# A change to a kernel

A Trainium2 kernel in Tile. Each change is traced through the code before it is run; then its result is given, and at the end why.

## The inputs

From the reference program:

~~~python
D_MODEL = 1024
BATCH = 1
SEQ = 512
DEPTH = 1
CHUNK = 64
CONV_W = 4
EPS = 1e-6
DN_HEADS = 4
DN_DK = 128
DN_DV = 128
DN_QK = DN_HEADS * DN_DK
DN_V = DN_HEADS * DN_DV
DN_CONV_CH = 2 * DN_QK + DN_V
ML_HEADS = 4
ML_DK = 64
ML_DV = 128
ML_QK = ML_HEADS * ML_DK
ML_V = ML_HEADS * ML_DV
D_MIX = DN_V + ML_V
OFF_DN_QKV = 0
OFF_DN_Z = OFF_DN_QKV + DN_CONV_CH
OFF_DN_B = OFF_DN_Z + DN_V
OFF_DN_A = OFF_DN_B + DN_HEADS
OFF_ML_QK = OFF_DN_A + DN_HEADS
OFF_ML_V = OFF_ML_QK + 2 * ML_QK
OFF_ML_O = OFF_ML_V + ML_V
OFF_ML_I = OFF_ML_O + ML_V
OFF_ML_F = OFF_ML_I + ML_HEADS
D_IN = OFF_ML_F + ML_HEADS
N_EXPERTS = 32
TOP_K = 4
D_FF = D_MODEL
SWIGLU_LIMIT = 7.0
SWIGLU_ALPHA = 1.702
MOE_BLOCK = 256
kernel_name = 'hymba_gdn_mlstm_moe_adaln_block'
~~~

The reference program's inputs, by name, type and shape:

~~~text
x: float32 [1, 512, 1024]
c: float32 [1, 1024]
w_ada: float32 [1, 1024, 6144]
b_ada: float32 [1, 6144]
norm_mix: float32 [1, 1024]
w_in: float32 [1, 1024, 3600]
dn_conv: float32 [1, 4, 1536]
dn_a_log: float32 [1, 4]
dn_dt_bias: float32 [1, 4]
dn_norm: float32 [1, 128]
ml_conv: float32 [1, 4, 512]
ml_i_bias: float32 [1, 4]
ml_f_bias: float32 [1, 4]
ml_norm: float32 [1, 512]
w_out: float32 [1, 1024, 1024]
norm_ffn: float32 [1, 1024]
w_router: float32 [1, 1024, 32]
b_router: float32 [1, 32]
w_gate_up: float32 [1, 32, 1024, 2048]
b_gate_up: float32 [1, 32, 2048]
w_down: float32 [1, 32, 1024, 1024]
b_down: float32 [1, 32, 1024]
w_ada_final: float32 [1024, 2048]
b_ada_final: float32 [2048]
norm_final: float32 [1024]
~~~

## The kernel

This version passes the check below. Parts that the changes do not touch are left out, as marked.

~~~python
import math
from contextlib import ExitStack
import concourse.bass as bass
import concourse.tile as tile
from concourse import mybir
F32 = mybir.dt.float32
F32R = mybir.dt.float32r
I32 = mybir.dt.int32
AF = mybir.ActivationFunctionType
ALU = mybir.AluOpType
ET = mybir.EngineType
AX = mybir.AxisListType
PSUM = bass.MemoryType.PSUM
DRAM = bass.MemoryType.DRAM
BIG = 1e30
EPS = 1e-6
# ... lines 17 to 26 stand in the diff
    return bass.AP(tensor=ap.tensor, offset=ap.offset + off, ap=pat)
def chain(*its):
    for i in its:
        yield from i
class Base:
    def __init__(s, ctx, tc, I, out):
        s.ctx, s.tc, s.nc, s.I, s.out = ctx, tc, tc.nc, I, out
        s.live = 0
# ... lines 35 to 44 left out
        s.reserve = 0
    def pause(s, n):
        for _ in range(n):
# ... lines 48 to 50 left out
    def slot(s, shape, dt=F32, name="slot"):
        s.live += 1
        assert s.live <= NSLOT, (name, s.live)
        s.note("+")
        return s.big.tile(shape, dt, name=name, tag="slot")
    def free(s, n=1):
        s.live -= n
        s.note("-")
    def t2(s, shape, dt=F32, name="t2"):
        return s.wk.tile(shape, dt, name=name, tag="t2")
# ... lines 61 to 64 left out
    def sm(s, shape, dt=F32, name="sm"):
        return s.smp.tile(shape, dt, name=name, tag="s%d" % (4 * math.prod(shape[1:])))
# ... lines 67 to 74 left out
    def fill(s, room=0):
        while s.live < NSLOT - room - s.reserve and s.pending and (s.ordered or s.pending[0][0][0] not in ("gu", "wd") or s.pending[0][0][1] == 0):
            s._load()
# ... lines 78 to 86 left out
    def get(s, key):
        while key not in s.ready:
            s.note("g")
            s._load()
        return s.ready.pop(key)
    def rsqrt(s, y, x, n):
        v = s.nc.vector
        ti = s.sm([128, n], I32, name="rsi")
        hs = s.sm([128, n], name="rsh")
        t = s.sm([128, n], name="rst")
        v.tensor_scalar(ti, x.bitcast(I32), 1, None, op0=ALU.logical_shift_right)
        v.tensor_scalar(y.bitcast(I32), ti, -1.0, 1597463007.0, op0=ALU.mult, op1=ALU.add)
        v.tensor_scalar(hs, x, -0.5, None, op0=ALU.mult)
        for _ in range(3):
            if n == 1:
                v.scalar_tensor_tensor(t, y, hs, y, op0=ALU.mult, op1=ALU.mult)
            else:
                v.tensor_mul(t, y, y)
                v.tensor_mul(t, t, hs)
            v.scalar_tensor_tensor(y, t, 1.5, y, op0=ALU.add, op1=ALU.mult)
    def setup(s):
        nc, tc, I, ctx = s.nc, s.tc, s.I, s.ctx
        s.cst = ctx.enter_context(tc.tile_pool(name="cst", bufs=1))
        s.fcx = ExitStack()
        s.smp = ctx.enter_context(tc.tile_pool(name="smp", bufs=7))
        s.big = ctx.enter_context(tc.tile_pool(name="big", bufs=NSLOT))
        s.drp = ctx.enter_context(tc.tile_pool(name="drp", bufs=1, space=DRAM))
        s.wk = s.fcx.enter_context(tc.tile_pool(name="wk", bufs=WK))
        s.fc = s.fcx.enter_context(tc.tile_pool(name="fc", bufs=1))
# ... lines 116 to 132 left out
        g.iota(jp, pattern=[[1, 128]], base=0, channel_multiplier=-1)
        pc = c.tile([128, 1], I32, name="pc")
        g.iota(pc, pattern=[[0, 1]], base=0, channel_multiplier=1)
        q4 = s.sm([128, 4], I32, name="q4")
        g.iota(q4, pattern=[[-32, 4]], base=0, channel_multiplier=1)
        b8 = c.tile([128, 8], I32, name="b8")
        g.iota(b8, pattern=[[-16, 8]], base=0, channel_multiplier=1)
        f16 = s.t2([128, 4, 16], I32, name="f16")
        g.iota(f16, pattern=[[1, 4], [0, 16]], base=0, channel_multiplier=0)
        io = s.cst.tile([128, 128], F32, name="io")
        g.iota(io, pattern=[[1, 128]], base=0, channel_multiplier=0, allow_small_or_imprecise_dtypes=True)
        s.io = io
# ... lines 145 to 160 left out
        small.append((s.dnw, dram(I["dn_norm"], 0, [[0, 128], [1, 128]])))
        s.mlw = c.tile([128, 512], F32, name="mlw")
        small.append((s.mlw, dram(I["ml_norm"], 0, [[0, 128], [1, 512]])))
        s.wr = c.tile([128, 8, 32], F32, name="wr")
        s.br = c.tile([1, 32], F32, name="br")
        small.append((s.wr, dram(I["w_router"], 0, [[32, 128], [128 * 32, 8], [1, 32]])))
        small.append((s.br, I["b_router"]))
        s.small = small
        s.pump()
        def cmp(shape, src, val, op, name, dt=F32, op1=None, v1=None, eng=v):
            t = (s.cst if name in ("ident", "Us") else c).tile(shape, dt, name=name)
# ... lines 172 to 174 left out
        s.ident = cmp([128, 128], jp, 0.0, ALU.is_equal, "ident")
        s.U = cmp([128, 128], jp, 0.0, ALU.is_ge, "U")
        s.Us = cmp([128, 128], jp, 0.0, ALU.is_gt, "Us")
        s.M1 = cmp([128, 128], jp, 0.0, ALU.is_lt, "M1", op1=ALU.mult, v1=BIG)
        s.M2 = cmp([128, 128], jp, 0.0, ALU.is_ge, "M2", op1=ALU.mult, v1=BIG)
        qb = s.sm([128, 4], name="bmt")
        v.tensor_scalar(qb, q4, 0.0, None, op0=ALU.is_ge)
        qc = s.sm([128, 4], name="bmt")
        v.tensor_scalar(qc, q4, 32.0, None, op0=ALU.is_lt)
        v.tensor_mul(qb, qb, qc)
        t = c.tile([128, 1], I32, name="pm")
        v.tensor_scalar(t, pc, 31, None, op0=ALU.bitwise_and)
        pmf = s.cst.tile([128, 1], F32, name="pmf")
        v.tensor_copy(pmf, t)
        s.pmf = pmf
# ... lines 190 to 196 stand in the diff
            n = len(range(lo, hi, st))
            g.iota(s.rp[:, lo:hi:st], pattern=[[d, n]], base=o, channel_multiplier=0, allow_small_or_imprecise_dtypes=True)
        s.tokc = s.cst.tile([128, 4], F32, name="tokc")
        g.iota(s.tokc, pattern=[[-128, 4]], base=4096, channel_multiplier=-1, allow_small_or_imprecise_dtypes=True)
        tq = s.sm([128, 1], I32, name="tq")
        v.tensor_scalar(tq, pc, 5, None, op0=ALU.logical_shift_right)
        s.qoff = s.cst.tile([128, 1], F32, name="qoff")
        v.tensor_copy(s.qoff, tq)
        v.tensor_scalar(s.qoff, s.qoff, 512.0, 4096.0, op0=ALU.mult, op1=ALU.add)
        tb = s.t2([8, 128], I32, name="tb")
        g.iota(tb, pattern=[[1, 4], [0, 32]], base=4, channel_multiplier=-1)
        v.tensor_scalar(tb, tb, 3, None, op0=ALU.bitwise_and)
        s.B8 = s.cst.tile([8, 128], F32R, name="B8")
        v.tensor_scalar(s.B8, tb, 0.0, None, op0=ALU.is_equal)
        s.SELg = cmp([128, 16], io[:, 0:16], pmf, ALU.is_equal, "SELg")
        t = c.tile([128, 1], I32, name="pb")
# ... lines 213 to 215 left out
        s.off16 = cmp([128, 4, 16], f16, pbf, ALU.is_equal, "off16", op1=ALU.mult, v1=-1.0)
        v.tensor_scalar(s.off16, s.off16, 1.0, None, op0=ALU.add)
        s.blk = c.tile([128, 8], F32, name="blk")
        v.tensor_scalar(s.blk, b8, 0.0, None, op0=ALU.is_ge)
# ... lines 220 to 224 left out
        s.one = s.cst.tile([128, 128], F32, name="one")
# ... lines 226 to 247 left out
        s.yd = s.drp.tile([ROWA[32], 1024], F32, name="yd")
        s.bgD = s.drp.tile([8, 32, 512], F32, name="bgD")
# ... lines 250 to 266 left out
        v, sc = nc.vector, nc.scalar
# ... lines 268 to 278 left out
    def ada_mm(s, gi, kk):
# ... lines 280 to 287 left out
        if kk == 7:
# ... lines 289 to 298 left out
            if gi:
                s.R[gi] = s.drp.tile([128, 512], F32, name=f"Rd{gi}")
                nc.gpsimd.dma_start(s.R[gi], t)
    def head(s):
        nc = s.nc
        v, sc, te = nc.vector, nc.scalar, nc.tensor
        ss = s.fc.tile([128, 4], F32, name="ssx")
        rs = s.fc.tile([128, 4], F32, name="rsx")
# ... lines 307 to 330 left out
        W, P = [s.unit_prep(UNITS[0], (v, nc.gpsimd))], []
# ... lines 332 to 365 left out
        W[0] = None
# ... lines 367 to 370 left out
        W[1] = None
# ... lines 372 to 380 left out
        v, sc, te = nc.vector, nc.scalar, nc.tensor
# ... lines 382 to 400 left out
        for kk in (2 * q, 2 * q + 1):
# ... lines 402 to 409 left out
        v, te = nc.vector, nc.tensor
        gps = s.b1([128, 512], name="gps")
        for kk in (0, 2, 4, 6, 1, 3, 5, 7):
# ... lines 413 to 427 left out
        v, sc = nc.vector, nc.scalar
# ... lines 429 to 442 left out
        sc.activation(e, e, AF.Exp, scale=-1.0)
# ... lines 444 to 459 left out
        nc.tensor.matmul(p, s.U, s.gl, start=True, stop=True)
# ... lines 461 to 469 left out
    def split(s, w, parts, engs=None):
# ... lines 471 to 477 left out
    def unit_prep(s, u, engs=None):
        return s.split(s.get(("win", u)), (slice(0, 4), slice(4, 8)), engs)
    def background(s):
        nc = s.nc
        te = nc.tensor
        adaq = [(g, k) for g in (1, 2, 3) for k in range(8)]
        W = {}
        W[2], W[3] = s.W0, s.W1
# ... lines 486 to 534 left out
        for _ in range(n):
            next(s.bg, None)
            s.pump()
    def late(s, name, shape):
# ... lines 539 to 545 left out
        v, sc = nc.vector, nc.scalar
# ... lines 547 to 557 left out
        sc.activation(a, p, AF.Copy, scale=w[3])
# ... lines 559 to 581 left out
        v, sc = nc.vector, nc.scalar
# ... lines 583 to 590 left out
        sc.activation(th, p, AF.Tanh, scale=0.5)
# ... lines 592 to 601 left out
UNITS = ["k0", "k1", "v0", "v1", "q0", "q1", "mq0", "mk0", "mv0", "mv1", "z0", "z1", "o0", "o1"]
# ... lines 603 to 605 left out
class Mixer(Base):
    def rownorm(s, kind, out, scale):
        yield from s.pause(2 if kind == "q" else 1)
        nc = s.nc
        v, sc, te = nc.vector, nc.scalar, nc.tensor
# ... lines 611 to 617 left out
        ss = s.t2([128, 512], name="ssr")
# ... lines 619 to 641 left out
    def dn_A(s, b):
        nc = s.nc
        v, sc, te = nc.vector, nc.scalar, nc.tensor
# ... lines 645 to 651 left out
        E = s.t2([128, 4, 128], name="E")
# ... lines 653 to 656 left out
        sc.activation(E, E, AF.Exp, scale=-1.0)
# ... lines 658 to 668 left out
    def dn_inv16(s):
# ... lines 670 to 678 left out
        W, W2 = s.t2([128, 2, 16, 16], name="inv"), s.t2([128, 2, 16, 16], name="inv")
# ... lines 680 to 709 left out
    def dn_inv(s, g):
        nc = s.nc
        v, sc, te = nc.vector, nc.scalar, nc.tensor
# ... lines 713 to 720 left out
        def of(t):
# ... lines 722 to 750 left out
        pw = s.b1([128, 8, 64], name="pi")
# ... lines 752 to 754 left out
        W = s.t2([128, 8, 64], name="iW")
        sc.copy(W[0:64], pw[0:64])
        yield
        pw = s.b1([128, 8, 64], name="pi")
# ... lines 759 to 765 left out
        v, te = nc.vector, nc.tensor
# ... lines 767 to 774 left out
        v, sc, te = nc.vector, nc.scalar, nc.tensor
# ... lines 776 to 793 left out
        s.last = b == 3
# ... lines 795 to 837 left out
        v, sc, te = nc.vector, nc.scalar, nc.tensor
# ... lines 839 to 870 left out
        sc.activation(s.em, s.em, AF.Exp, scale=-1.0)
# ... lines 872 to 879 left out
    def ml_P(s, h):
        nc = s.nc
        v, sc, te = nc.vector, nc.scalar, nc.tensor
# ... lines 883 to 886 left out
        E = s.t2([128, 4, 128], name="mE")
# ... lines 888 to 893 left out
        sc.activation(E, E, AF.Exp, scale=-1.0)
# ... lines 895 to 917 left out
        assert all(u in s.done for u in units), (units, s.done)
        while s.later:
            s.catch_up()
    def ml_step(s, b):
        nc = s.nc
        v, sc, te = nc.vector, nc.scalar, nc.tensor
# ... lines 924 to 930 left out
        P = [s.b1([128, 2, 256], name="pnum") for _ in range(2)]
# ... lines 932 to 985 left out
    def tail_rows(s):
        nc = s.nc
        s.B1 = s.slot([128, 2, 1024], name="B1")
# ... lines 989 to 996 left out
        def scale2():
            for n in range(2):
                ns = slice(512 * n, 512 * n + 512)
# ... lines 1000 to 1015 left out
    def mix_T(s, b):
        nc = s.nc
        Y = []
# ... lines 1019 to 1029 left out
    def mix_first(s, Y, mid):
        te = s.nc.tensor
        P = [s.b2([128, 512], name="pmx") for _ in range(2)]
# ... lines 1033 to 1043 left out
    def mix_mm(s, n, Y, mid=None):
        te = s.nc.tensor
        ns = slice(512 * n, 512 * n + 512)
        p = s.b2([128, 512], name="pmx")
        for kk in range(8):
            yh, yl = Y[kk // 4][0][:, kk % 4, :], Y[kk // 4][1][:, kk % 4, :]
            wh, wl = s.wo[kk][0][:, ns], s.wo[kk][1][:, ns]
# ... lines 1051 to 1056 left out
    def mix_add(s, b, n, p, ms):
        v = s.nc.vector
        ns = slice(512 * n, 512 * n + 512)
# ... lines 1060 to 1063 left out
    def norm2(s, ms):
        rs = s.sm([128, 1], name="rs2")
        ss = s.sm([128, 1], name="ss2")
# ... lines 1067 to 1073 left out
        v, te = nc.vector, nc.tensor
# ... lines 1075 to 1088 left out
        for kk in range(8):
# ... lines 1090 to 1097 left out
        for kk in range(4):
# ... lines 1099 to 1105 left out
        for kk in range(8):
# ... lines 1107 to 1115 left out
        v, te = nc.vector, nc.tensor
        lg, m8, sel = s.lg[:, b, :], s.m8[:, b, :], s.sel[:, b, :]
        v.tensor_reduce(lg, p.rearrange("p (j e) -> p e j", j=4), axis=AX.X, op=ALU.add)
        v.scalar_tensor_tensor(lg, lg, rs, s.cv, op0=ALU.mult, op1=ALU.add)
# ... lines 1120 to 1127 left out
        v.tensor_reduce(nd, e4, axis=AX.X, op=ALU.add)
# ... lines 1129 to 1139 left out
    def h2_rows(s, b, rs, h2, n, eng):
# ... lines 1141 to 1143 left out
        ns = slice(512 * n, 512 * n + 512)
# ... lines 1145 to 1155 left out
        for _ in steps:
            s.tick(n)
    def front(s):
        nc, I = s.nc, s.I
        v, sc = nc.vector, nc.scalar
        s.setup()
        c = s.fc
        with s.tc.tile_pool(name="psf", bufs=1, space=PSUM) as ps:
# ... lines 1164 to 1200 left out
            Y = s.mix_T(0)
            scale2 = s.tail_rows()
            s.load_x()
            s.xd = s.drp.tile([512, 1024], F32, name="xd").rearrange("(b p) d -> p b d", p=128)
# ... lines 1205 to 1209 left out
            for b in range(4):
# ... lines 1211 to 1230 left out
                if b < 3:
                    Y = Y1
# ... lines 1233 to 1238 left out
                rs = s.norm2(ms)
# ... lines 1240 to 1263 left out
    its = list(its)
    while its:
        its = [i for i in its if next(i, s_end) is not s_end]
# ... lines 1267 to 1269 left out
class Block(Mixer):
    def scratch(s):
        sc = s.slot([128, 2048], name="sc")
# ... lines 1273 to 1275 left out
        s.ca, s.cb, s.pw = (sc[:, 128 * i:128 * i + 128].rearrange("p (b e) -> p b e", e=32) for i in range(3))
# ... lines 1277 to 1290 left out
    def lists(s):
# ... lines 1292 to 1299 left out
        s.idx = s.cst.tile([128, 6, 32], I32, name="idx")
        pos = s.sm([128, 4], name="pos0")
        nc.vector.scalar_tensor_tensor(pos, s.ex[:, :, 0], 1.0, s.sel[:, :, 0], op0=ALU.add, op1=ALU.mult)
        P = s.t2([128, 4, 128], name="P")
# ... lines 1304 to 1312 left out
    def rounds(s, a, b):
        v = s.nc.vector
        for r in range(a, b):
            t = s.L[:, 8 * r:8 * r + 8]
            v.max(t, s.keyT)
            if r < 23:
                v.match_replace(s.keyT, t, s.keyT, 0.0)
    def index(s, u, p):
        for q in range(4):
            s.nc.tensor.matmul(p[32 * q:32 * q + 32, 0:32], s.L[:, 32 * u:32 * u + 32], s.pm2, start=True, stop=True)
        s.nc.vector.tensor_scalar(s.idx[:, u], p[:, 0:32], -1.0, s.qoff, op0=ALU.mult, op1=ALU.add)
    def routing(s):
        nc, c = s.nc, s.cst
        v, sc, te = nc.vector, nc.scalar, nc.tensor
# ... lines 1327 to 1352 left out
        s.aT = s.B2[:, 1].rearrange("p (e u k t) -> p e u k t", e=2, u=2, k=8)
        s.xT = s.B1[:, 0].rearrange("p (e u k t) -> p e u k t", e=2, u=2, k=8)
        s.xTx = s.B1[:, 1].rearrange("p (u k t) -> p u k t", u=4, k=8)
        s.aTx = s.h2s.rearrange("p e (u k t) -> p e u k t", u=4, k=8)
# ... lines 1357 to 1360 left out
    def gather(s, dst, idx):
        s.nc.gpsimd.indirect_dma_start(dst, None, s.xd4.rearrange("q t c -> (q t) c"),
                                       bass.IndirectOffsetOnAxis(ap=idx, axis=0),
                                       bounds_check=2047, oob_is_err=False)
    def permute(s, out, x, p, xT):
        te = s.nc.tensor
# ... lines 1367 to 1371 left out
    def weights(s):
        nc, c = s.nc, s.mc
        v = nc.vector
        B = [128, 4, 32]
        cum = s.t2(B, name="cum")
        v.scalar_tensor_tensor(cum, s.ex, 1.0, s.sel, op0=ALU.add, op1=ALU.mult)
        s.pos = c.tile(B, F32, name="pos")
# ... lines 1379 to 1386 left out
        v.tensor_reduce(z, s.ex, axis=AX.X, op=ALU.add)
# ... lines 1388 to 1393 left out
        v.tensor_copy(s.pw, p)
        yield
        cf, cx = s.sm([128, 32], name="cf"), s.sm([128, 32], name="cx")
        R = s.place
        v.tensor_copy(cf, s.cnt)
        v.tensor_sub(cx, cf, R[:, 1])
        v.tensor_scalar(cx, cx, 0.0, None, op0=ALU.max)
        s.mx = c.tile([1, 1], I32, name="mx")
        v.tensor_reduce(s.mx, cx[0:1], axis=AX.X, op=ALU.max)
# ... lines 1403 to 1407 left out
        sel, row = s.sel, s.ex
        v.tensor_scalar(sel, s.pos, 0.0, None, op0=ALU.is_ge)
        def rows(i):
            return R[:, i].unsqueeze(1).to_broadcast(B)
        v.tensor_sub(cf, s.cx[:, 1], R[:, 4])
        v.tensor_add(row, s.pos, rows(2))
        v.tensor_tensor(s.lg, s.pos, rows(0), op=ALU.is_ge)
        v.tensor_mul(s.lg, s.lg, rows(3))
        v.tensor_add(row, row, s.lg)
        v.tensor_tensor(s.lg, s.pos, rows(1), op=ALU.is_ge)
        v.tensor_mul(s.lg, s.lg, cf.unsqueeze(1).to_broadcast(B))
        v.tensor_add(row, row, s.lg)
# ... lines 1420 to 1425 stand in the diff
            v.tensor_scalar(s.cb, s.ca, k + 1.0, None, op0=ALU.is_equal)
            v.tensor_mul(s.lg, s.cb, row)
            v.tensor_reduce(rid[:, :, k], s.lg, axis=AX.X, op=ALU.add)
            v.tensor_mul(s.cb, s.cb, s.pw)
            v.tensor_reduce(s.wk4[:, :, k], s.cb, axis=AX.X, op=ALU.add)
            if k % 2:
                yield
        s.rid = c.tile([128, 4, 4], I32, name="rid")
        v.tensor_copy(s.rid, rid)
        s.free()
        s.fill()
    def place_rows(s):
        g = s.nc.gpsimd
        s.place = s.mc.tile([128, 5, 32], F32, name="place")
        for e, (su, mu) in enumerate(UNITS_OF):
            b = ROWB[e] - 32 * su
            for i, n in enumerate((32 * su, 32 * mu, ROWA[e], b - ROWA[e], b + 32 * mu)):
                g.memset(s.place[:, i, e:e + 1], float(n))
    def moe_weights(s):
        gu, wd = s.I["w_gate_up"], s.I["w_down"]
        s.reg = {}
        def up(n, kk):
            return lambda: gu[0, bass.ds(s.expert(n), 1), 128 * kk:128 * kk + 128, :].rearrange("o p c -> (o p) c")
        def down(n, k):
            return lambda: wd[0, bass.ds(s.expert(n), 1), 256 * k:256 * k + 256, :].rearrange(
                "o (a p) c -> (o p) a c", a=2)
        def load_up(n):
            for kk in range(8):
                s.pending.append((("gu", n, kk), [128, 2048], up(n, kk)))
        def load_down(n):
            for k in range(4):
                s.pending.append((("wd", n, k), [128, 2, 1024], down(n, k)))
# ... lines 1458 to 1467 stand in the diff
        if n not in s.reg:
            while len(s.reg) > 2:
                del s.reg[min(s.reg)]
            s.reg[n] = s.nc.sync.value_load(s.perm[0:1, n:n + 1], min_val=0, max_val=31)
        return s.reg[n]
    def load_bias(s, n):
        t = s.bp.tile([8, 512], F32R, name="bias")
        e = s.nc.gpsimd.value_load(s.perm[0:1, n:n + 1], min_val=0, max_val=31) if n else 0
        s.nc.gpsimd.dma_start(t.bitcast(F32), s.bgD[:, bass.ds(e, 1), :].rearrange("j o c -> j (o c)"))
        return t
    def add_bias(s, U, bias):
        s.nc.tensor.matmul(U, s.B8, bias, start=True, stop=False)
    def up32(s, W, x, U, kk):
        w = W.rearrange("p (a j c) -> p a j c", j=4, c=32)
        for j in range(4):
            s.nc.tensor.matmul(U[32 * j:32 * j + 32, :], x[:, kk, :], w[:, :, j, :], start=False, stop=kk == 7)
    def act(s, U, n, aT):
# ... lines 1485 to 1487 left out
        v.tensor_scalar(g, U[:, :, 0:256], 7.0, None, op0=ALU.min)
        nc.scalar.activation(sg, g, AF.Sigmoid, scale=1.702)
        v.tensor_scalar(up, U[:, :, 256:512], 7.0, -7.0, op0=ALU.min, op1=ALU.max)
        v.tensor_mul(sg, sg, g)
        v.scalar_tensor_tensor(up, up, 1.0, sg, op0=ALU.add, op1=ALU.mult)
        v.transpose(aT.rearrange("p u k t -> p (u k t)"), up.rearrange("p u c -> p (u c)"))
    def act_all(s, U, E, n, a, ax):
        s.act(U[:, 0:min(n, 2)], min(n, 2), a[:, 0:min(n, 2)])
        if n > 2:
            s.act(E[:, 0:n - 2], n - 2, ax[:, 0:n - 2])
    def down32(s, W, a, y, kt, start):
        for j in range(4):
            s.nc.tensor.matmul(y[32 * j:32 * j + 32, :], a[:, kt, :], W[:, kt % 2, 256 * j:256 * j + 256],
                               start=start, stop=kt == 7)
    def scaled(s, y, t):
        s.nc.vector.tensor_mul(t, y, s.g2j)
# ... lines 1504 to 1506 left out
    def count(s, e, engs):
        return s.nc.values_load(s.cnt[0:1, e:e + 1], engines=engs, min_val=0, max_val=512,
                                skip_runtime_bounds_check_because="a count of 512 tokens")
# ... lines 1510 to 1526 left out
    def up(s, e, mid=None):
        nc = s.nc
        su, mu = UNITS_OF[e]
        U = s.u([128, 2, 512], "U")
        E = s.e([128, 4, 512], "E") if mu > 2 else None
# ... lines 1532 to 1534 left out
        bias = s.bias.pop(e)
# ... lines 1536 to 1540 left out
        if e == 0:
            W = [s.get(("gu", 0, kk)) for kk in range(4)]
# ... lines 1543 to 1552 left out
            s.act_all(U, E, 4, a, ax)
            return
        if mu == su:
            for kk in range(8):
                w = s.get(("gu", e, kk))
                for u in range(su):
                    s.up32(w, xs[u], outs[u], kk)
                done()
            s.act_all(U, E, su, a, ax)
            return
        for k0 in (0, 4):
            W = {kk: s.get(("gu", e, kk)) for kk in range(k0, k0 + 4)}
            for kk in W:
                for u in range(su):
                    s.up32(W[kk], xs[u], outs[u], kk)
            if k0:
                s.act_all(U, E, su, a, ax)
            def step(u):
                if k0 == 0:
                    s.add_bias(outs[u], bias)
                for kk in W:
                    s.up32(W[kk], xs[u], outs[u], kk)
                if k0:
                    t = a[:, u:u + 1] if u < 2 else ax[:, u - 2:u - 1]
                    s.act((U[:, u:u + 1] if u < 2 else E[:, u - 2:u - 1]), 1, t)
# ... lines 1578 to 1583 stand in the diff
        W = []
        for u0 in range(0, su, 2):
            us = range(u0, min(u0 + 2, su))
            ys = [s.y([128, 256], "y") for u in us]
            for kt in range(8):
                if kt % 2 == 0 and u0 == 0:
                    W.append(s.get(("wd", e, kt // 2)))
                for u in us:
                    s.down32(W[kt // 2], at[u], ys[u - u0], kt, kt == 0)
                if kt % 2 and us.stop == mu:
                    W[kt // 2] = None
                    s.free()
                    s.fill()
            t = s.yp.tile([128, 2, 256], F32, name="ys")[:, 0:len(us)]
            for u in us:
                s.scaled(ys[u - u0], t[:, u - u0])
            r = ROWA[e] + 32 * u0
            s.send(t, s.yd[r:r + 32 * len(us)])
        if mu > su:
            ym = s.yp.tile([128, 2, 256], F32, name="ym", bufs=1)
            def step(u):
                y = s.y([128, 256], "y")
                for kt in range(8):
                    s.down32(W[kt // 2], at[u], y, kt, kt == 0)
                s.scaled(y, ym[:, u - su])
            s.more(e, step)
            del W
            s.free(4)
            s.fill()
            def rows(u):
                r = ROWB[e] + 32 * (u - su)
                s.send(ym[:, u - su:u - su + 1], s.yd[r:r + 32])
            s.more(e, rows, s.count(e, [ET.Pool]))
    def moe(s):
        nc = s.nc
        engs = [ET.PE, ET.Activation, ET.DVE]
        s.bias, s.c = {}, {}
        todo = s.weights()
        s.bias[0] = s.load_bias(0)
        s.turn(0)
        nc.vector.transpose(s.xTx[:, 0:2].rearrange("p u k t -> p (u k t)"), s.XG[:, 1].rearrange("p u c -> p (u c)"))
        s.rounds(2, 8)
        def mid():
            for u in range(2):
# ... lines 1628 to 1634 stand in the diff
                r = slice(32 * j, 32 * j + 32)
                g.tensor_copy(s.g2j[r], s.B2[r, 1, 256 * j:256 * j + 256])
# ... lines 1637 to 1687 stand in the diff
            with tc.For_i(0, 32, 1):
                oh = s.sm([128, 32], name="oh")
                ie = s.sm([1, 3], I32, name="ie")
                pos = s.sm([128, 4], name="posc")
                t = s.t2([128, 4, 32], name="oht")
                r = s.sm([128, 1], name="ohr")
                v.tensor_scalar(oh, s.io[:, 0:32], cur, None, op0=ALU.is_equal)
                def at(x):
                    v.tensor_mul(t[:, 0], x, oh)
                    v.tensor_reduce(r, t[:, 0], axis=AX.X, op=ALU.add)
                v.tensor_mul(t, s.pos, oh.unsqueeze(1).to_broadcast([128, 4, 32]))
                v.tensor_reduce(pos, t, axis=AX.X, op=ALU.add)
                at(s.place[:, 1])
                v.tensor_scalar(pos, pos, r, None, op0=ALU.subtract)
                for i in range(2):
                    at(s.cx[:, i])
                    v.tensor_copy(ie[:, 2 * i:2 * i + 1], r[0:1])
                v.tensor_copy(t[0:1, 1], s.perm)
                v.tensor_mul(t[0:1, 0], t[0:1, 1], oh[0:1])
                v.tensor_reduce(r[0:1], t[0:1, 0], axis=AX.X, op=ALU.add)
# ... lines 1708 to 1714 stand in the diff
                        P = s.t2([128, 4, 128], name="P")
                        for b in range(4):
                            v.tensor_scalar(P[:, b], s.io, 128.0 * g, pos[:, b:b + 1], op0=ALU.add, op1=ALU.is_equal)
                        p = s.y([128, 4], "y")
                        for u in range(4):
                            for b in range(4):
                                for q in range(4):
                                    te.matmul(p[32 * q:32 * q + 32, u:u + 1], P[:, b, 32 * u:32 * u + 32], s.tokc[:, b:b + 1],
                                              start=b == 0, stop=b == 3)
                        ix = s.sm([128, 4], I32, name="ix")
                        v.tensor_scalar(ix, p, -1.0, s.qoff, op0=ALU.mult, op1=ALU.add)
                        for u in range(4):
                            nc.gpsimd.indirect_dma_start(s.XGx[:, u], None, s.xd4.rearrange("q t c -> (q t) c"),
                                                         bass.IndirectOffsetOnAxis(ap=ix[:, u:u + 1], axis=0),
# ... lines 1729 to 1766 stand in the diff
            t = s.slot([128, 2, 1024], name="x")
            s.nc.sync.dma_start(t, s.xd[:, 2 * a:2 * a + 2])
            s.x += [t[:, 0], t[:, 1]]
    def bdown(s):
        nc = s.nc
        p = s.y([128, 4, 128], "y")
        for b in range(4):
            nc.tensor.transpose(p[0:32, b, :], s.w[:, b, :], s.ident)
        s.wT = s.mc.tile([32, 4, 128], F32, name="wT")
        nc.scalar.copy(s.wT, p[0:32])
        t = s.slot([32, 2, 1024], name="bd")
        nc.sync.dma_start(t[:, 0], s.I["b_down"][0] if len(s.I["b_down"].shape) == 3 else s.I["b_down"])
        nc.sync.dma_start(t[:, 1].rearrange("p (j n) -> p j n", j=2), dram(s.R[2], 64 * 512, [[0, 32], [32 * 512, 2], [1, 512]]))
        nc.gpsimd.tensor_mul(t[:, 0], t[:, 0], t[:, 1])
        s.bd = t[:, 0]
    def bias_down(s):
        for b in range(4):
            for n in range(2):
                ns = slice(512 * n, 512 * n + 512)
# ... lines 1786 to 1827 stand in the diff
        s.fcx.close()
        with tc.tile_pool(name="psm", bufs=1, space=PSUM) as ps:
            s.u = lambda sh, n: ps.tile(sh, F32, name=n, tag="u", bufs=1)
            s.e = lambda sh, n: ps.tile(sh, F32, name=n, tag="e", bufs=1)
            s.y = lambda sh, n: ps.tile(sh, F32, name=n, tag="y", bufs=2)
            with tc.tile_pool(name="wkm", bufs=3) as s.wk, tc.tile_pool(name="mc", bufs=1) as s.mc, \
                    tc.tile_pool(name="bp", bufs=2) as s.bp, tc.tile_pool(name="ap", bufs=2) as s.ap, \
                    tc.tile_pool(name="yp", bufs=2) as s.yp:
# ... lines 1836 to 1844 stand in the diff
def kernel(**inputs):
    import numpy as np
    import concourse.bacc as bacc
    from concourse.bass_utils import run_bass_kernel_spmd
    nc = bacc.Bacc("TRN2", target_bir_lowering=False, num_devices=1)
    arrays, I = {}, {}
    for name in _INS:
        a = np.ascontiguousarray(inputs[name])
        arrays["in_" + name] = a
        I[name] = nc.dram_tensor("in_" + name, a.shape, mybir.dt.from_np(a.dtype), kind="ExternalInput").ap()
    out = nc.dram_tensor("out_0", (1, 512, 1024), F32, kind="ExternalOutput").ap()
    with tile.TileContext(nc) as tc, ExitStack() as ctx:
        ctx.enter_context(tc.manual_schedule())
        Block(ctx, tc, I, out).all()
    return run_bass_kernel_spmd(nc, [arrays], core_ids=[0]).results[0]["out_0"]
~~~

## The check

Each version is built for the chip and then run in the instruction-level simulator with its race detector on. The run must end, and the outputs must be finite and agree with the reference within bounds. A version can fail by a data race, a semaphore race, a deadlock, NaN or inf, wrong values, a read of memory that it has not written, or a refusal by the build. The simulator fills memory that was never written with NaN and refuses most reads of bytes that still belong to an earlier tile. Tile gives a tile its slot at its first write; tiles of one tag take their slots in the order in which the code first writes them, while other ready work may be reordered; a deadlock over slots is found when the kernel is built. The race detector takes semaphore waits and drains, with what follows from them, as order. Queue order serves between TensorE's matmuls and transposes, except in the row-tile case below; on another engine it does not order a compute instruction's write after an earlier compute instruction's read, whatever the distance. It also counts as data races, when nothing orders them, two engines on one PSUM bank and 32-partition quadrant, reads included; two matmuls from different row tiles of one tiling mode into one bank and quadrant; and two Pool instructions in which different Q7 cores both read or both write the same 16 partitions, the cores being counted from each operand's start partition. A wait on an engine's compute instruction covers its earlier compute instructions. Most reads of SBUF or PSUM bytes last written under another tensor's name are refused, padding included.

## Change 1, to the kernel above

~~~diff
--- before.py
+++ after.py
@@ -17,10 +17,10 @@
 NSLOT = 20
 WK = 12
 SMALL = {1: 4, 3: 4, 5: 5, 6: 3}
-ORDER = [(0, 1, 1, 1, 0), (1, 2, 1, 1, 31), (31, 32, 1, 1, 30), (5, 16, 5, 1, 1), (18, 19, 1, 1, 4), (21, 30, 2, 1, 5), (22, 31, 2, -1, 14), (2, 5, 1, -1, 29), (6, 10, 1, -1, 26), (11, 15, 1, -1, 22), (16, 18, 1, -1, 18), (19, 21, 1, -1, 16)]
+ORDER = [(0, 1, 1, 1, 0), (1, 5, 1, -1, 29), (5, 16, 5, 1, 1), (18, 19, 1, 1, 4), (21, 30, 2, 1, 5), (22, 29, 2, -1, 13), (6, 10, 1, -1, 25), (11, 15, 1, -1, 21), (16, 18, 1, -1, 17), (19, 21, 1, -1, 15), (30, 32, 1, -1, 31)]
 RANK = [o + d * ((n - lo) // st) for n in range(32) for lo, hi, st, d, o in ORDER if n in range(lo, hi, st)]
 PLAN = [10, 0, 1, 1, 2, 2, 2, 0, 0, 0, 3, 0, 1, 0, 0, 0, 3, 0, 1, 0, 0, 0, 3, 0, 1, 0, 0, 0, 3, 0, 0, 0, 0, 0, 3, 0, 1, 0, 0, 0, 2, 0, 0, 0, 0, 0, 3, 0, 1, 0, 0, 0, 3, 0, 0, 0, 0, 0, 0, 0, 1, 0, 0, 0, 0, 0, 0, 0, 0, 0, 2, 0, 0, 0, 0, 1, 0, 0, 0, 0, 0, 0, 0, 0, 0, 0, 0, 0, 0, 0, 0, 0, 0, 0, 0, 0, 0, 0, 0, 0, 0, 0, 0, 0, 0, 0, 0, 0, 0, 0, 0, 0, 0, 0, 0, 0, 0, 0, 0, 0, 0, 0, 0, 0, 0, 0, 0, 0, 0, 0, 0, 0, 0, 0, 0, 0, 0, 0, 0, 0, 0, 0, 0, 0, 0, 0, 0, 0, 0, 0, 0, 0, 0, 0, 0, 0, 0, 0, 0, 0, 0, 0, 0, 0, 0, 0, 0, 0, 0, 0, 0, 0, 0, 0, 0, 0, 0, 0, 0, 0, 0, 0, 0, 0, 0, 0, 0, 0, 0, 0, 0]
-UNITS_OF = [[(4, 4), (4, 6), (3, 4), (2, 3), (2, 2), (1, 2)][sum(r >= k for k in (1, 5, 10, 16, 26))] for r in RANK]
+UNITS_OF = [[(4, 4), (4, 6), (3, 4), (2, 3), (2, 2), (1, 2), (1, 1)][sum(r >= k for k in (1, 5, 10, 16, 26, 30))] for r in RANK]
 ROWB = [2432 + 32 * sum(m - a for a, m in UNITS_OF[:n]) for n in range(32)]
 ROWA = [2432 + 32 * sum(m - a for a, m in UNITS_OF) + 32 * sum(a for a, m in UNITS_OF[:n]) for n in range(33)]
 def dram(ap, off, pat):
@@ -190,7 +190,7 @@
         s.keyr = c.tile([128, 32], F32, name="kr")
         v.tensor_scalar(s.keyr, io[:, 0:32], 0.0, 1e6, op0=ALU.is_equal, op1=ALU.mult)
         v.tensor_sub(s.keyr, s.keyr, io[:, 0:32])
-        s.m32 = c.tile([128, 32], F32, name="m32")
+        s.m32 = s.cst.tile([128, 32], F32, name="m32")
         v.tensor_scalar(s.m32, io[:, 0:32], pmf, None, op0=ALU.is_equal)
         s.rp = c.tile([128, 32], F32, name="rp")
         for lo, hi, st, d, o in ORDER:
@@ -1420,6 +1420,12 @@
         for b in range(4):
             v.tensor_tensor_scan(s.ca[:, b, :], s.one[:, 0:32], sel[:, b, :], 0.0, ALU.mult, ALU.add)
         v.tensor_mul(s.ca, s.ca, sel)
+        s.wl = c.tile([128, 4, 2], F32, name="wl")
+        v.tensor_copy(s.wl, s.pw[:, :, 30:32])
+        late = s.sm([128, 4, 2], name="late")
+        v.tensor_scalar(late, s.pos[:, :, 30:32], 32.0, None, op0=ALU.is_ge)
+        v.tensor_mul(row[:, :, 30:32], row[:, :, 30:32], late)
+        v.tensor_mul(s.pw[:, :, 30:32], s.pw[:, :, 30:32], late)
         rid = s.sm([128, 4, 4], name="ridf")
         s.wk4 = c.tile([128, 4, 4], F32, name="wk4")
         for k in range(4):
@@ -1458,10 +1464,13 @@
         load_up(0)
         load_down(0)
         load_up(1)
-        for n in range(2, 32):
+        for n in range(2, 30):
             load_up(n)
             load_down(n - 1)
-        load_down(31)
+        load_down(29)
+        for n in (30, 31):
+            load_up(n)
+            load_down(n)
     def expert(s, n):
         if n == 0:
             return 0
@@ -1578,6 +1587,19 @@
             s.more(e, step)
             del W
             done(4)
+    def down_last(s, e):
+        y = s.y([128, 256], "y")
+        for kt in range(8):
+            if kt % 2 == 0:
+                w = s.get(("wd", e, kt // 2))
+            s.down32(w, s.aT[:, e % 2, 0], y, kt, kt == 0)
+            if kt % 2:
+                w = None
+                s.free()
+                s.fill()
+        t = s.yp.tile([128, 2, 256], F32, name="ys")
+        s.scaled(y, t[:, 0])
+        return t
     def down(s, e):
         su, mu = UNITS_OF[e]
         at = [s.aT[:, e % 2, u] if u < 2 else s.aTx[:, e % 2, u - 2] for u in range(mu)]
@@ -1628,7 +1650,6 @@
                 s.index(u, s.y([128, 32], "y"))
                 s.gather(s.XG[:, 1, u], s.idx[:, u, 1:2])
             s.bias[1] = s.load_bias(1)
-            s.rounds(8, 24)
             g = nc.gpsimd
             g.memset(s.XGx, 0.0)
             for j in range(4):
@@ -1637,51 +1658,55 @@
             s.place_rows()
         s.up(0, mid)
         s.turn(1)
-        for u in range(2, 6):
-            s.index(u, s.y([128, 32], "y"))
         s.c[1] = s.count(1, engs)
-        next(todo)
         for e in range(1, 32):
             if e < 31:
                 for u in range(2):
                     s.gather(s.XG[:, (e + 1) % 2, u], s.idx[:, u, e + 1:e + 2])
                 s.gather_more(e + 1)
                 s.bias[e + 1] = s.load_bias(e + 1)
-            if e == 30:
-                s.reserve = 0
+            if e == 28:
+                s.reserve = 3
+            if e == 29:
                 s.load_xd()
                 s.bdown()
-            if e == 29:
-                s.reserve = 3
+                s.reserve = 6
+            if e == 30:
+                s.last_slots()
+                s.reserve = 0
+                s.overflow()
+                for k in range(4):
+                    s.fetch(k)
             s.up(e)
             if e < 31:
                 s.turn(e + 1)
                 s.turn_more(e + 1)
-            if e == 31:
-                early = [s.fetch(0), s.fetch(1)]
-            if e < 31 and UNITS_OF[e + 1][1] > UNITS_OF[e + 1][0]:
-                s.c[e + 1] = s.count(e + 1, engs)
-            s.down(e - 1)
+                if UNITS_OF[e + 1][1] > UNITS_OF[e + 1][0]:
+                    s.c[e + 1] = s.count(e + 1, engs)
+            if e < 30:
+                s.down(e - 1)
+            if e == 29:
+                s.down(29)
+                s.bias_down()
+            if e == 1:
+                s.rounds(8, 16)
+            if e == 2:
+                s.rounds(16, 24)
+            if e == 3:
+                for u in range(2, 6):
+                    s.index(u, s.y([128, 32], "y"))
             next(todo, None)
             if e == 30:
-                s.bias_down()
-        for k in range(2):
-            s.combine(k, early.pop(0))
-            s.free(2)
-        early = s.fetch(2)
-        s.B3 = s.slot([128, 2, 1024], name="B3")
-        for h in range(2):
-            s.nc.sync.dma_start(s.B3[:, h].rearrange("p (j n) -> p j n", j=2),
-                                dram(s.R[3], 64 * 512 * (1 - h), [[0, 128], [32 * 512, 2], [1, 512]]))
-        s.down(31)
-        s.combine(2, early)
-        s.free(2)
+                y = s.down_last(30)
+                s.late_prep()
+                s.late_add(30, y)
+                s.norm_all()
+                s.late_rows()
+        s.late_end(s.down_last(31))
     def overflow(s):
         nc, tc, c, I = s.nc, s.tc, s.mc, s.I
         v, te = nc.vector, nc.tensor
         m = nc.values_load(s.mx, min_val=0, max_val=512, skip_runtime_bounds_check_because="a count of 512 tokens")
-        W = [s.big.tile([128, 2048], F32, name="wov", tag="slot") for _ in range(8)]
-        D = [t.rearrange("p (a b) -> p a b", a=2) for t in W]
         with tc.If(m > 0):
             cur = s.sm([128, 1], name="cur")
             v.memset(cur, 0.0)
@@ -1708,7 +1733,7 @@
                 v.tensor_copy(ie[:, 1:2], r[0:1])
                 n = nc.values_load(ie[:, 0:1], min_val=0, max_val=512,
                                    skip_runtime_bounds_check_because="a count of 512 tokens")
-                e = nc.scalar.value_load(ie[:, 1:2], min_val=0, max_val=31)
+                e = nc.sync.value_load(ie[:, 1:2], min_val=0, max_val=31)
                 y0 = nc.gpsimd.value_load(ie[:, 2:3], min_val=0, max_val=2048)
                 def group(g):
                     with tc.If(n > 128 * g):
@@ -1729,38 +1754,41 @@
                                                          bounds_check=2047, oob_is_err=False)
                             v.transpose(s.xTx[:, u].rearrange("p k t -> p (k t)"), s.XGx[:, u])
                         bias = s.bp.tile([8, 512], F32R, name="bias")
-                        nc.scalar.dma_start(bias.bitcast(F32), s.bgD[:, bass.ds(e, 1), :].rearrange("j o c -> j (o c)"))
+                        nc.sync.dma_start(bias.bitcast(F32), s.bgD[:, bass.ds(e, 1), :].rearrange("j o c -> j (o c)"))
                         E = s.e([128, 4, 512], "E")
-                        for kk in range(8):
-                            nc.scalar.dma_start(W[kk], I["w_gate_up"][0, bass.ds(e, 1), 128 * kk:128 * kk + 128, :].rearrange(
-                                "o p c -> (o p) c"))
                         for u in range(4):
                             s.add_bias(E[:, u], bias)
-                            for kk in range(8):
-                                s.up32(W[kk], s.xTx[:, u], E[:, u], kk)
+                        for kk in range(8):
+                            for h in range(4):
+                                w = s.t2([128, 512], name="wov")
+                                nc.sync.dma_start(w, I["w_gate_up"][0, bass.ds(e, 1), 128 * kk:128 * kk + 128, 512 * h:512 * h + 512].rearrange(
+                                    "o p c -> (o p) c"))
+                                w = w.rearrange("p (a j c) -> p a j c", j=4, c=32)
+                                for u in range(4):
+                                    for j in range(4):
+                                        te.matmul(E[32 * j:32 * j + 32, u, 128 * h:128 * h + 128], s.xTx[:, u, kk, :], w[:, :, j, :],
+                                                  start=False, stop=kk == 7 and h == 3)
+                        for u in range(4):
                             s.act(E[:, u:u + 1], 1, s.aTx[:, 0, u:u + 1])
-                        for k in range(4):
-                            nc.scalar.dma_start(D[k], I["w_down"][0, bass.ds(e, 1), 256 * k:256 * k + 256, :].rearrange(
-                                "o (a p) c -> (o p) a c", a=2))
+                        Y = s.e([128, 4, 512], "E")
+                        for kt in range(8):
+                            for h in range(2):
+                                w = s.t2([128, 512], name="wov")
+                                nc.sync.dma_start(w, I["w_down"][0, bass.ds(e, 1), 128 * kt:128 * kt + 128, 512 * h:512 * h + 512].rearrange(
+                                    "o p c -> (o p) c"))
+                                for u in range(4):
+                                    for j in (2 * h, 2 * h + 1):
+                                        te.matmul(Y[32 * j:32 * j + 32, u, 0:256], s.aTx[:, 0, u, kt, :], w[:, 256 * (j % 2):256 * (j % 2) + 256],
+                                                  start=kt == 0, stop=kt == 7)
                         for u in range(4):
-                            y = s.y([128, 256], "y")
-                            for kt in range(8):
-                                s.down32(D[kt // 2], s.aTx[:, 0, u], y, kt, kt == 0)
                             o = 128 * g + 32 * u
                             t = s.yp.tile([128, 2, 256], F32, name="ys")[:, 0:1]
-                            s.scaled(y, t[:, 0])
+                            s.scaled(Y[:, u, 0:256], t[:, 0])
                             s.send(t, s.yd[o:o + 2080][bass.ds(y0, 32), :])
                         if g < 2:
                             group(g + 1)
                 group(0)
                 v.tensor_scalar(cur, cur, 1.0, None, op0=ALU.add)
-            for b in range(4):
-                nc.sync.dma_start(s.x[b], s.xd[:, b])
-            s.bias_down()
-            for k in range(4):
-                s.fetch(k, s.yk)
-                if k < 3:
-                    s.combine(k, s.yk)
     def load_xd(s):
         s.x = []
         for a in range(2):
@@ -1786,42 +1814,101 @@
                 p = s.y([128, 512], "y")
                 s.nc.tensor.matmul(p, s.wT[:, b, :], s.bd[:, ns], start=True, stop=True)
                 s.nc.vector.tensor_add(s.x[b][:, ns], s.x[b][:, ns], p)
-    def fetch(s, k, ys=None):
-        if ys is None:
-            ys = []
-            for a in range(2):
-                t = s.slot([128, 2, 1024], name="yk")
-                ys += [t[:, 0], t[:, 1]]
-        for b in range(4):
-            s.nc.gpsimd.indirect_dma_start(ys[b], None, s.yd[0:ROWA[29 + k]],
+    def last_slots(s):
+        s.yk = []
+        for a in range(4):
+            t = s.slot([128, 2, 1024], name="yk")
+            s.yk += [t[:, 0], t[:, 1]]
+        s.B3 = s.slot([128, 2, 1024], name="B3")
+        for h in range(2):
+            s.nc.sync.dma_start(s.B3[:, h].rearrange("p (j n) -> p j n", j=2),
+                                dram(s.R[3], 64 * 512 * (1 - h), [[0, 128], [32 * 512, 2], [1, 512]]))
+        t = s.slot([128, 2048], name="last")
+        s.io5, s.PT, s.zl = t[:, 0:512], t[:, 512:1024], t[:, 1664:1920]
+        s.P1 = t[:, 1024:1152].rearrange("p (b t) -> p b t", b=4)
+        s.sj = t[:, 1152:1664].rearrange("p (h c) -> p h c", h=2)
+        s.nc.gpsimd.iota(s.io5, pattern=[[1, 512]], base=0, channel_multiplier=0, allow_small_or_imprecise_dtypes=True)
+    def fetch(s, k):
+        ys = s.yk[4 * (k % 2):4 * (k % 2) + 4]
+        for b in range(4):
+            s.nc.gpsimd.indirect_dma_start(ys[b], None, s.yd[0:ROWA[30]],
                                            bass.IndirectOffsetOnAxis(ap=s.rid[:, b, k:k + 1], axis=0))
-        return ys
-    def combine(s, k, ys):
         for b in range(4):
             s.nc.vector.scalar_tensor_tensor(s.x[b], ys[b], s.wk4[:, b, k:k + 1], s.x[b], op0=ALU.mult, op1=ALU.add)
-    def final(s):
-        nc = s.nc
-        v, sc, g = nc.vector, nc.scalar, nc.gpsimd
+    def late_prep(s):
+        nc = s.nc
+        v, c = nc.vector, s.mc
+        tf, q5 = s.sm([128, 2], name="tf"), s.sm([128, 1], name="q5")
+        v.tensor_scalar(q5, s.qoff, -4096.0, None, op0=ALU.add)
+        v.tensor_copy(tf, s.idx[:, 0, 30:32])
+        v.tensor_scalar(tf, tf, q5, None, op0=ALU.subtract)
+        v.tensor_scalar(s.PT, s.io5, tf[:, 0:1], None, op0=ALU.is_equal)
+        for b in range(4):
+            v.tensor_scalar(s.P1[:, b], s.io[:, 0:32], s.pos[:, b, 31:32], None, op0=ALU.is_equal)
+        f = s.sm([128, 1], name="of")
+        v.tensor_scalar(f, tf[:, 1:2], 4.0, None, op0=ALU.mult)
+        v.scalar_tensor_tensor(f, q5, 1.0 / 512, f, op0=ALU.mult, op1=ALU.add)
+        s.oidx = c.tile([128, 1], I32, name="oidx")
+        v.tensor_copy(s.oidx, f)
+        for h in range(2):
+            for j in range(4):
+                r = slice(32 * j, 32 * j + 32)
+                nc.gpsimd.tensor_copy(s.sj[r, h], s.B3[r, h, 256 * j:256 * j + 256])
+    def late_add(s, e, y):
+        for b in range(4):
+            for n in range(2):
+                p = s.y([128, 512], "y")
+                for j in (2 * n, 2 * n + 1):
+                    r = slice(32 * j, 32 * j + 32)
+                    s.nc.tensor.matmul(p[:, 256 * (j % 2):256 * (j % 2) + 256], s.PT[r, 128 * b:128 * b + 128], y[r, 0],
+                                       start=True, stop=True)
+                ns = slice(512 * n, 512 * n + 512)
+                s.nc.vector.scalar_tensor_tensor(s.x[b][:, ns], p, s.wl[:, b, e - 30:e - 29], s.x[b][:, ns], op0=ALU.mult, op1=ALU.add)
+    def norm_all(s):
+        nc = s.nc
+        v, sc = nc.vector, nc.scalar
         ov = s.out.rearrange("o (b p) d -> p (o b) d", p=128)
-        ss, rs = s.mc.tile([128, 4, 2], F32, name="ssf"), s.mc.tile([128, 4], F32, name="rsf")
-        B3 = s.B3
-        for b in range(4):
-            y, x = s.yk[b], s.x[b]
-            j2 = s.big.tile([128, 1024], F32, name="jq", tag="slot")
-            for n in range(2):
-                ns = slice(512 * n, 512 * n + 512)
-                v.scalar_tensor_tensor(x[:, ns], y[:, ns], s.wk4[:, b, 3:4], x[:, ns], op0=ALU.mult, op1=ALU.add)
-                sc.activation(j2[:, ns], x[:, ns], AF.Square, scale=1.0 / 32, accum_out=ss[:, b, n:n + 1])
-            t = s.sm([128, 1], name="nst")
-            c = slice(b, b + 1)
-            v.tensor_scalar(t, ss[:, b, 0:1], ss[:, b, 1:2], EPS, op0=ALU.add, op1=ALU.add)
-            s.rsqrt(rs[:, c], t, 1)
-            j = s.big.tile([128, 1024], F32, name="fj", tag="slot")
-            for n in range(2):
-                h = slice(512 * n, 512 * n + 512)
-                v.scalar_tensor_tensor(j[:, h], x[:, h], rs[:, c], B3[:, 0, h], op0=ALU.mult, op1=ALU.mult)
-                (v if b == 3 and n == 0 else g).tensor_add(j[:, h], j[:, h], B3[:, 1, h])
-                (sc, nc.sync)[n].dma_start(ov[:, b, h], j[:, h])
+        ss, rs = s.mc.tile([128, 4], F32, name="ssf"), s.mc.tile([128, 4], F32, name="rsf")
+        for b in range(4):
+            sc.activation(s.yk[b], s.x[b], AF.Square, scale=1.0 / 32, accum_out=ss[:, b:b + 1])
+        v.tensor_scalar(ss, ss, EPS, None, op0=ALU.add)
+        s.rsqrt(rs, ss, 4)
+        for b in range(4):
+            j = s.yk[b]
+            v.scalar_tensor_tensor(j, s.x[b], rs[:, b:b + 1], s.B3[:, 0], op0=ALU.mult, op1=ALU.mult)
+            v.tensor_add(j, j, s.B3[:, 1])
+            sc.dma_start(ov[:, b], j)
+    def late_rows(s):
+        te = s.nc.tensor
+        p = s.u([128, 2, 512], "U")
+        s.xl = p[:, 0, 0:256]
+        w = p[:, 1, 0:1]
+        for b in range(4):
+            for j in range(4):
+                te.matmul(s.xl[32 * j:32 * j + 32, :], s.P1[:, b], s.x[b][:, 256 * j:256 * j + 256], start=b == 0, stop=b == 3)
+        for b in range(4):
+            for j in range(4):
+                te.matmul(w[32 * j:32 * j + 32, :], s.P1[:, b], s.wl[:, b, 1:2], start=b == 0, stop=b == 3)
+        s.ws = s.mc.tile([128, 1], F32, name="ws")
+        s.nc.vector.tensor_copy(s.ws, w)
+        s.nc.vector.tensor_copy(s.zl, s.xl)
+    def late_end(s, y):
+        nc = s.nc
+        v = nc.vector
+        z = s.zl
+        v.scalar_tensor_tensor(z, y[:, 0], s.ws, z, op0=ALU.mult, op1=ALU.add)
+        ss, rs = s.sm([128, 1], name="ssl"), s.sm([128, 1], name="rsl")
+        nc.scalar.activation(y[:, 1], z, AF.Square, scale=1.0 / 32, accum_out=ss)
+        p = s.y([128, 1], "y")
+        for j in range(4):
+            nc.tensor.matmul(p[32 * j:32 * j + 32, :], s.m32, ss, start=True, stop=True)
+        t = s.sm([128, 1], name="nst")
+        v.tensor_scalar(t, p, EPS, None, op0=ALU.add)
+        s.rsqrt(rs, t, 1)
+        v.scalar_tensor_tensor(z, z, rs, s.sj[:, 0], op0=ALU.mult, op1=ALU.mult)
+        v.tensor_add(z, z, s.sj[:, 1])
+        nc.gpsimd.indirect_dma_start(s.out.rearrange("o t (q c) -> (o t q) c", q=4), bass.IndirectOffsetOnAxis(ap=s.oidx, axis=0),
+                                     z, None, bounds_check=2047, oob_is_err=False)
     def all(s):
         s.front()
         tc = s.tc
@@ -1836,9 +1923,6 @@
                 s.XGx = s.mc.tile([128, 4, 256], F32, name="XGx")
                 s.g2j = s.mc.tile([128, 256], F32, name="g2j")
                 s.moe()
-                s.yk = s.fetch(3)
-                s.overflow()
-                s.final()
 _INS = ["x", "c", "w_ada", "b_ada", "norm_mix", "w_in", "dn_conv", "dn_a_log", "dn_dt_bias", "dn_norm",
         "ml_conv", "ml_i_bias", "ml_f_bias", "ml_norm", "w_out", "norm_ffn", "w_router", "b_router",
         "w_gate_up", "b_gate_up", "w_down", "b_down", "w_ada_final", "b_ada_final", "norm_final"]
~~~

### Trace

1. The hunks in order.
   - ORDER and UNITS_OF: positions 30 and 31 get ranks 31 and 30 with a new unit pair (1, 1). ROWA and ROWB move.
   - `m32` moves from `fc` to `cst`.
   - weights: `wl`, `late`; `row` and `pw` are masked for experts 30 and 31.
   - The load order of the last experts changes; `down_last` is new, with PSUM tag y.
   - Rounds and index move to e = 1, 2, 3. One `next(todo)` goes.
   - The tail is rearranged. Overflow streams t2 tiles through sync and uses tag e twice.
   - `last_slots`, `fetch`, `late_prep`, `late_add`, `norm_all`, `late_rows` and `late_end` replace `combine` and `final`.

2. Does ORDER still cover every rank? Position 0 has 0; 1..4 have 29..26; 5, 10, 15 have 1..3; 18 has 4; 21, 23, 25, 27, 29 have 5..9; 22, 24, 26, 28 have 13..10; 6..9 have 25..22; 11..14 have 21..18; 16, 17 have 17, 16; 19, 20 have 15, 14; 30, 31 have 31, 30. All 32 appear once.

3. Are indices for units 2 to 5 late? Positions 1 to 4 are (1, 2), so they use units 0 and 1 only. Position 5 has rank 1, (4, 6); `gather_more(5)` comes at the start of e = 4. `index(2..5)` is written at e = 3, after `rounds(8, 16)` at e = 1 and `rounds(16, 24)` at e = 2, which make L columns 64 to 191. The indices are in time.

4. Could `weights` free its scratch slot before these reads? The visible yields are one after `pw` and two at k = 1 and 3, so `s.free()` runs on the fourth `next` at the earliest. The first `next` is now at the end of e = 1, so the free is at e = 4 or later, after the index calls of e = 3. Where keyT and L live is left out.

5. `m32` is read in `late_end`, after `s.fcx.close()`. Its move to `cst` keeps it alive. `ident`, `io` and `qoff` are in `cst` too. This closes.

6. Load order: pending has gu29, wd28, wd29, gu30, wd30, gu31, wd31. Calls: e = 29 does `up(29)`, `down(28)`, `down(29)`; e = 30 does `up(30)`, `down_last(30)`; e = 31 does `up(31)`, and `down_last(31)` follows. These match. Slot reserve: 3 for two x slots and one bd, then 6 for four yk, B3 and last, which is exactly what `last_slots` takes.

7. Late slice layout in the `last` slot: io5 0:512, PT 512:1024, P1 1024:1152 as 4 by 32, sj 1152:1664, zl 1664:1920, all inside 2048. `late_prep` writes PT, P1 and sj; `last_slots` writes io5; `late_rows` writes zl. Every one has a writer before its reader.

8. Scatter indices. A filled slot has idx = 512q + token; subtracting q5 = 512q leaves the token, and `oidx` = 4·token + q, the row of `(o t q) c`. An empty slot leaves 4096 and gives 16384 + q, above 2047, skipped by the bounds check. Tokens of one expert are distinct, so no row repeats. The earlier `sc.dma_start(ov[:, b], j)` writes the same `out`; both name the tensor, so Tile adds the wait.

9. The masked fetch. For a token with pos below 32 at expert 30 or 31, `row` times `late` gives row 0 and weight 0. `fetch` then reads `yd` row 0. The visible writers of the rows below 2432 are only the sends in overflow, under `tc.If(m > 0)`. If no expert overflows and no left-out line fills `yd`, this is a read of memory that was never written, and the weight 0 does not excuse it. The lines after the `yd` allocation are left out, so this stays possible and is not settled.

10. Overflow: E is [128, 4, 512], with each u a bank. Weight column block h gives output columns 128h to 128h + 127, as `(a j c)` with a = 4 in 512 columns. The bias matmul starts each bank; the rest use start=False. Y starts each quadrant's group with kt == 0, and j picks quadrants, so one group per bank and quadrant. All contractions are K = 128, column tiles only, which the Trainium skill ("PSUM — Partial Sum Buffer") lets share a bank. This closes.

11. `late_add`, first trip, b = 0, n = 0. `p = s.y([128, 512], "y")` is 2048 bytes per partition, one bank. For j = 0, r = 0:32: `matmul(p[:, 0:256], s.PT[0:32, 0:128], y[0:32, 0])`. For j = 1, r = 32:64: `matmul(p[:, 256:512], s.PT[32:64, 0:128], y[32:64, 0])`. Both operands start at partition 0 in the first and at 32 in the second, with K = 32, so the row tiles are 0 and 1. Both outputs start at partition 0 and cover 128 partitions, so they share the tiling mode and all four quadrants of one bank.

12. Is there an order between them? They write disjoint columns, but bank and quadrant decide. Both are TensorE instructions with no wait between; the `scalar_tensor_tensor` reading p comes after both. The Trainium skill ("PSUM — Partial Sum Buffer") states that two TensorE writes from different row tiles of one tiling mode into one bank and quadrant raise the collision, and ("TensorE: Matmul & The Clock Gate") that matmuls on different row groups run concurrently, starting about 4 ns apart. Queue order therefore does not serve. The check counts exactly this pair.

13. Middle trip b = 2, n = 1: j = 2 and 3 use rows 64:96 and 96:128, again into columns 0:256 and 256:512 of one bank. Last trip b = 3, n = 1 is the same. All eight tiles carry the pair, without any condition on the data.

14. Remaining places. `late_rows` uses K = 128 and column tiles; xl and w are in two banks of U. In `late_end`, `m32` is [128, 32] with K = 128, four column tiles, one column each. `norm_all` reads B3 after its DMA. These close.

15. Weighing: the unordered row-tile pair in `late_add` occurs on every run and schedule. The `yd` row 0 read comes a little earlier but depends on data and on left-out lines. The forecast is a data race, a PSUM bank conflict between two matmuls.

Verdict before the run: it fails with a data race (chance of passing: 5 in 100).

### Result

The version deadlocked.

~~~text
DeadlockException: Deadlock detected!
Tile bias_13673 (needed by I-13523, BassTileConditionalBlock from kernel.py::1710) is waiting for a slot of tag 'bias' (without tag= or offset=, a tile's tag is its name) of pool 'bp' (bufs=2); all of that tag's slots are held by bias_12974, bias_13496.
If the tiles on a line above must be live at the same time, raise bufs= for their tag or give some of them another tag.
  line 1940, in kernel: with tile.TileContext(nc) as tc, ExitStack() as ctx:
~~~

## Trying a fix

Pool `bp` has two slots of tag `bias`. The block at line 1710 is `with tc.If(m > 0):` in `overflow`, which needs bias_13673. At e = 29 the loop loads bias[30], and at the top of e = 30 it loads bias[31]; these are bias_12974 and bias_13496. Only `up(30)` and `up(31)` read them, and both come after the overflow block. The added call `s.overflow()` before `s.up(e)` sets the cycle off; before the change it followed all `up` calls. A repair must leave one slot free. Loading bias[31] after `overflow` does so without more memory; one slot serves successive groups, as tag `e` with bufs=1 does. The deadlock also hid the separate fault of steps 11 to 13 in `late_add`: row tiles sharing a bank. It is mended with one PSUM tile for each j.

~~~diff
--- before.py
+++ after.py
@@ -1665,5 +1665,6 @@
                     s.gather(s.XG[:, (e + 1) % 2, u], s.idx[:, u, e + 1:e + 2])
                 s.gather_more(e + 1)
-                s.bias[e + 1] = s.load_bias(e + 1)
+                if e < 30:
+                    s.bias[e + 1] = s.load_bias(e + 1)
             if e == 28:
                 s.reserve = 3
@@ -1676,4 +1677,5 @@
                 s.reserve = 0
                 s.overflow()
+                s.bias[31] = s.load_bias(31)
                 for k in range(4):
                     s.fetch(k)
@@ -1857,11 +1859,9 @@
     def late_add(s, e, y):
         for b in range(4):
-            for n in range(2):
-                p = s.y([128, 512], "y")
-                for j in (2 * n, 2 * n + 1):
-                    r = slice(32 * j, 32 * j + 32)
-                    s.nc.tensor.matmul(p[:, 256 * (j % 2):256 * (j % 2) + 256], s.PT[r, 128 * b:128 * b + 128], y[r, 0],
-                                       start=True, stop=True)
-                ns = slice(512 * n, 512 * n + 512)
+            for j in range(4):
+                p = s.y([128, 256], "y")
+                r = slice(32 * j, 32 * j + 32)
+                s.nc.tensor.matmul(p, s.PT[r, 128 * b:128 * b + 128], y[r, 0], start=True, stop=True)
+                ns = slice(256 * j, 256 * j + 256)
                 s.nc.vector.scalar_tensor_tensor(s.x[b][:, ns], p, s.wl[:, b, e - 30:e - 29], s.x[b][:, ns], op0=ALU.mult, op1=ALU.add)
     def norm_all(s):
~~~

During overflow only bias[30] holds a slot, so the group tiles take the other, and bias[31] follows once they are done. In `late_add` consecutive row tiles get different banks, and a bank is reused only after VectorE has read it. No space is added. The main risk left is step 9: masked entries fetch `yd` row 0, which may never have been written. Other faults may also have been hidden by the build refusal. Chance of passing: 56 in 100.

The patched version deadlocked.

~~~text
DeadlockException: Deadlock detected!
Tile bias_13662 (needed by I-13512, BassTileConditionalBlock from kernel.py::1712) is waiting for a slot of tag 'bias' (without tag= or offset=, a tile's tag is its name) of pool 'bp' (bufs=2); only 1 of that tag's slots is held (by bias_12974), but this control-flow block can't start until as many are free as its body uses.
If the tiles on a line above must be live at the same time, raise bufs= for their tag or give some of them another tag.
  line 1940, in kernel: with tile.TileContext(nc) as tc, ExitStack() as ctx:
~~~

### A second try, on top of the first

The run shows that the cause was half right and its patch fell short. Moving bias[31] freed one slot, but the message says that only bias_12974, which is bias[30], is held, and that the block at line 1712, `with tc.If(m > 0):`, starts only when as many slots are free as its body uses. The body has a `bias` tile in each of three nested groups, so the first try's argument about one slot was wrong; with bufs=2 both must be free. bias[30] is loaded at e = 29 and read only by `up(30)`, after overflow. Both loads are therefore moved behind `s.overflow()`, as no bias was held there before the change. A larger bufs might only raise the body's need. Step 9's read is separate and rests on left-out lines; masked entries now fetch row ROWA[0], which `down(0)` wrote.

~~~diff
--- before.py
+++ after.py
@@ -1425,5 +1425,7 @@
         late = s.sm([128, 4, 2], name="late")
         v.tensor_scalar(late, s.pos[:, :, 30:32], 32.0, None, op0=ALU.is_ge)
+        v.tensor_scalar(row[:, :, 30:32], row[:, :, 30:32], -float(ROWA[0]), None, op0=ALU.add)
         v.tensor_mul(row[:, :, 30:32], row[:, :, 30:32], late)
+        v.tensor_scalar(row[:, :, 30:32], row[:, :, 30:32], float(ROWA[0]), None, op0=ALU.add)
         v.tensor_mul(s.pw[:, :, 30:32], s.pw[:, :, 30:32], late)
         rid = s.sm([128, 4, 4], name="ridf")
@@ -1665,5 +1667,5 @@
                     s.gather(s.XG[:, (e + 1) % 2, u], s.idx[:, u, e + 1:e + 2])
                 s.gather_more(e + 1)
-                if e < 30:
+                if e < 29:
                     s.bias[e + 1] = s.load_bias(e + 1)
             if e == 28:
@@ -1677,5 +1679,6 @@
                 s.reserve = 0
                 s.overflow()
-                s.bias[31] = s.load_bias(31)
+                for n in (30, 31):
+                    s.bias[n] = s.load_bias(n)
                 for k in range(4):
                     s.fetch(k)
~~~

No bias tile is held when the overflow block starts, so both slots are free; bias[30] and bias[31] then take them, ready for `up(30)` and `up(31)`. The redirected row is written long before `fetch`, its weight is zero, and the row numbers stay exact in fp32. The same rule for blocks could still bite at another tag, and no simulator run has yet tested the rearranged tail, so races or wrong values may remain. Chance of passing: 60 in 100.

The patched version passed the check.

The patch cures the slot deadlock: no loop bias is held when the overflow block starts. It gives up issuing the bias loads for experts 30 and 31 ahead of that block. "The deadlock also hid the separate fault" was claimed by the first try, but no run reported that race. The hunks for `late_add` and row `ROWA[0]` were not tested alone; the latter guesses at left-out lines. The patched version was not run on a chip.

## Why change 1 failed

The deciding rule comes from the second message: a control-flow block that allocates from a tag starts only when as many of that tag's slots are free as its body needs for its new tiles, here both. Under this kernel's `tc.manual_schedule()`, which keeps every engine in the written order, releases that are written after the block cannot help it to start.

In the earlier kernel `s.overflow()` was called after `s.moe()`, when every loop bias had been consumed and `bp` had both slots free.

On a chip. The build stops while the instructions are being ordered, so no program exists and nothing reaches a chip.

The trace in hindsight. Step 10 went through the moved overflow but checked only banks and accumulation. It passed over `bias = s.bp.tile([8, 512], F32R, name="bias")`. Its statement that all contractions are K = 128 is also false: the bias matmul contracts over the 8 rows of `s.B8`, though this has no part in the deadlock.

Step 6 counted live tiles for tag `slot` alone, and no step counted those of tag `bias`. The printed `bufs=2` of pool `bp` had to be compared with the tiles held across the block plus the two free slots that its body needs.

Steps 11 to 13 describe K = 32 matmuls from two row tiles into one bank. The recount holds: eight tiles, each with such a pair, and the check's rule and the PSUM page both cover it. No run tested it, because the build stopped first and the first try had already split the tiles. Step 15 ranked it without asking what the build meets earlier.

The masked read of row 0 in step 9 was not reached either. The patched version reads another row, and the lines shown do not settle whether row 0 was ever written.

To carry over. When a control-flow block that allocates from a shared tag is added or moved, count the tiles of every tag it uses that are already written and still have a use in it or after it, and compare that count plus the slots its whole body needs free with `bufs`.
